# Skewed SBUF placement of the split weight buffers (projection, gate/up and down weights), with a smaller DMA scratch to make room

A Trainium2 kernel in raw Bass, reviewed for correctness before it was run.

## The reference

~~~python
import jax, jax.numpy as jnp
from jax import lax
import numpy as np
D_MODEL = 1024
BATCH = 1
SEQ = 1024
DEPTH = 1
HEAD_DIM = 64
N_Q_HEADS = D_MODEL // HEAD_DIM
N_KV_HEADS = N_Q_HEADS // 4
GQA_GROUP = N_Q_HEADS // N_KV_HEADS
ATTN_WIDTH = N_Q_HEADS * HEAD_DIM
KV_WIDTH = N_KV_HEADS * HEAD_DIM
WINDOW = 128
BLOCK = 128
CONV_WIDTH = D_MODEL
CONV_K = 3
D_FF = -(-8 * D_MODEL // (3 * 256)) * 256
SPLIT_SIZES = (ATTN_WIDTH, KV_WIDTH, KV_WIDTH, CONV_WIDTH, CONV_WIDTH, CONV_WIDTH, D_MODEL, D_MODEL)
IN_WIDTH = sum(SPLIT_SIZES)
SPLIT_POINTS = np.cumsum(SPLIT_SIZES)[:-1].tolist()
ALPHA = (2.0 * DEPTH) ** 0.25
BETA = (8.0 * DEPTH) ** -0.25
LN_EPS = 1e-5
NEG_INF = -1e30
kernel_name = "hybrid_shortconv_swa_sink_alibi_deepnorm"
def layer_norm(x, g, b):
    xf = x.astype(jnp.float32)
    mu = jnp.mean(xf, axis=-1, keepdims=True)
    var = jnp.mean(jnp.square(xf - mu), axis=-1, keepdims=True)
    y = (xf - mu) * lax.rsqrt(var + LN_EPS) * g.astype(jnp.float32) + b.astype(jnp.float32)
    return y.astype(x.dtype)
def alibi_slopes(n_heads):
    return np.array([2.0 ** (-8.0 * (i + 1) / n_heads) for i in range(n_heads)], dtype=np.float32)
def short_conv_mixer(b_gate, c_gate, h, conv_w):
    u = c_gate * h
    rhs = conv_w[:, None, :].astype(u.dtype)
    y = lax.conv_general_dilated(u, rhs, window_strides=(1,), padding=[(CONV_K - 1, 0)],
                                 dimension_numbers=('NWC', 'WIO', 'NWC'),
                                 feature_group_count=CONV_WIDTH)
    return b_gate * y
def sliding_window_attention(q, k, v, sinks):
    bsz, seq = q.shape[0], q.shape[1]
    nblk = seq // BLOCK
    qb = q.reshape(bsz, nblk, BLOCK, N_KV_HEADS, GQA_GROUP, HEAD_DIM)
    def band(t):
        tb = t.reshape(bsz, nblk, BLOCK, N_KV_HEADS, HEAD_DIM)
        prev = jnp.pad(tb[:, :-1], ((0, 0), (1, 0), (0, 0), (0, 0), (0, 0)))
        return jnp.concatenate([prev, tb], axis=2)
    kb, vb = band(k), band(v)
    scores = jnp.einsum('bnqkgd,bnskd->bnkgqs', qb, kb).astype(jnp.float32) * (HEAD_DIM ** -0.5)
    qi = np.arange(BLOCK)[:, None]
    kj = np.arange(2 * BLOCK)[None, :]
    dist = BLOCK + qi - kj
    in_window = (dist >= 0) & (dist < WINDOW)
    key_pos = (np.arange(nblk)[:, None] - 1) * BLOCK + np.arange(2 * BLOCK)[None, :]
    valid = in_window[None] & (key_pos >= 0)[:, None, :]
    slopes = alibi_slopes(N_Q_HEADS).reshape(N_KV_HEADS, GQA_GROUP)
    bias = -slopes[:, :, None, None] * np.abs(dist).astype(np.float32)[None, None]
    scores = jnp.where(valid[None, :, None, None], scores + bias, NEG_INF)
    sink = sinks.astype(jnp.float32).reshape(N_KV_HEADS, GQA_GROUP)[:, :, None, None]
    m = jnp.maximum(jnp.max(scores, axis=-1, keepdims=True), sink)
    p = jnp.exp(scores - m)
    probs = p / (jnp.sum(p, axis=-1, keepdims=True) + jnp.exp(sink - m))
    out = jnp.einsum('bnkgqs,bnskd->bnqkgd', probs.astype(v.dtype), vb)
    return out.reshape(bsz, seq, ATTN_WIDTH)
def setup_inputs(seed: int = 0) -> dict:
    key = jax.random.key(seed)
    ks = jax.random.split(key, 13)
    f32 = jnp.float32
    x = jax.random.normal(ks[0], (BATCH, SEQ, D_MODEL), f32)
    w_in = jax.random.normal(ks[1], (DEPTH, D_MODEL, IN_WIDTH), f32) * D_MODEL ** -0.5
    conv_w = jax.random.normal(ks[2], (DEPTH, CONV_K, CONV_WIDTH), f32) * CONV_K ** -0.5
    attn_sinks = jax.random.normal(ks[3], (DEPTH, N_Q_HEADS), f32) * 0.5
    w_out = jax.random.normal(ks[4], (DEPTH, D_MODEL, D_MODEL), f32) * (D_MODEL ** -0.5 * BETA)
    ln1_g = 1.0 + 0.02 * jax.random.normal(ks[5], (DEPTH, D_MODEL), f32)
    ln1_b = 0.02 * jax.random.normal(ks[6], (DEPTH, D_MODEL), f32)
    w_gate = jax.random.normal(ks[7], (DEPTH, D_MODEL, D_FF), f32) * D_MODEL ** -0.5
    w_up = jax.random.normal(ks[8], (DEPTH, D_MODEL, D_FF), f32) * D_MODEL ** -0.5
    w_down = jax.random.normal(ks[9], (DEPTH, D_FF, D_MODEL), f32) * (D_FF ** -0.5 * BETA)
    ln2_g = 1.0 + 0.02 * jax.random.normal(ks[10], (DEPTH, D_MODEL), f32)
    ln2_b = 0.02 * jax.random.normal(ks[11], (DEPTH, D_MODEL), f32)
    return {"x": x, "w_in": w_in, "conv_w": conv_w, "attn_sinks": attn_sinks, "w_out": w_out,
            "ln1_g": ln1_g, "ln1_b": ln1_b, "w_gate": w_gate, "w_up": w_up, "w_down": w_down,
            "ln2_g": ln2_g, "ln2_b": ln2_b}
def reference(x, w_in, conv_w, attn_sinks, w_out, ln1_g, ln1_b, w_gate, w_up, w_down, ln2_g, ln2_b):
    bsz, seq = x.shape[0], x.shape[1]
    for l in range(DEPTH):
        proj = jnp.einsum('bsd,de->bse', x, w_in[l])
        q, k, v, cb, cc, ch, g_conv, g_attn = jnp.split(proj, SPLIT_POINTS, axis=-1)
        y_conv = short_conv_mixer(cb, cc, ch, conv_w[l])
        y_attn = sliding_window_attention(q, k, v, attn_sinks[l])
        merged = jax.nn.sigmoid(g_conv) * y_conv + jax.nn.sigmoid(g_attn) * y_attn
        mix = jnp.einsum('bse,ed->bsd', merged, w_out[l])
        x = layer_norm(ALPHA * x + mix, ln1_g[l], ln1_b[l])
        hid = jax.nn.silu(jnp.einsum('bsd,df->bsf', x, w_gate[l])) * jnp.einsum('bsd,df->bsf', x, w_up[l])
        ffn = jnp.einsum('bsf,fd->bsd', hid, w_down[l])
        x = layer_norm(ALPHA * x + ffn, ln2_g[l], ln2_b[l])
    return x.reshape(bsz, seq, D_MODEL)
_drawn_inputs = setup_inputs
def setup_inputs(seed=0):
    import zlib
    import numpy as np
    out = dict(_drawn_inputs(seed))
    spreads = {}
    factors = {'attn_sinks': 7.906, 'ln2_g': 2.923, 'ln2_b': 2.83}
    for name, (base, spread) in spreads.items():
        noise = np.random.default_rng([zlib.crc32(name.encode()), seed]).standard_normal(out[name].shape)
        drawn = base * np.exp(spread * noise) if base else spread * noise
        out[name] = __import__('jax').numpy.asarray(drawn.astype(out[name].dtype))
    for name, factor in factors.items():
        out[name] = (out[name] * factor).astype(out[name].dtype)
    return out
~~~

## The kernel before

This version passed the check below.

Parts that the change does not touch are left out, as marked.

~~~python
from contextlib import ExitStack
import numpy as np
import concourse.bass as bass
from concourse import mybir
F32 = mybir.dt.float32
F32R = mybir.dt.float32r
ALU = mybir.AluOpType
ACT = mybir.ActivationFunctionType
AX_X = mybir.AxisListType.X
P = 128
D = 1024
S = 1024
DT = D // P
HALF = 512
HD = 64
NQ, NKV = 16, 4
G = NQ // NKV
NB = S // P
DFF = 2816
FT = DFF // P
NG = FT // 2
ALPHA = 2.0 ** 0.25
EPS = 1e-5
NEG = -1e30
SCALE = HD ** -0.5
COL_Q, COL_K, COL_V = 0, D, D + NKV * HD
COL_CB = COL_V + NKV * HD
COL_CC, COL_CH, COL_GC, COL_GA = (COL_CB + D * n for n in (1, 2, 3, 4))
PRO_TILES = 4
TILES = [("q", 0), ("q", 1), ("ga", 0), ("ga", 1)] + [(x, j) for j in (0, 1) for x in ("cc", "ch", "gc", "cb")]
PRO_UNITS = [(0, 0), (1, 0), (0, 1), (1, 1), (2, 0), (2, 1), (3, 0), (3, 1)]
NT = len(TILES)
IN_TILES = PRO_TILES + NKV * NT
OUT_TILES = 2 * DT
COLS = {"q": COL_Q, "ga": COL_GA, "cc": COL_CC, "ch": COL_CH, "cb": COL_CB, "gc": COL_GC}
def head_schedule():
    first = 4
    steps = []
    for u in range(2 * NT):
        v = u - first
        if v >= 2 and v % 2 == 0 and (v - 2) // 2 < NB:
            steps.append(("scores", (v - 2) // 2))
        steps.append(("unit", u))
        if v >= 3 and v % 2 == 1 and (v - 3) // 2 < NB:
            steps.append(("turn", (v - 3) // 2))
        if v >= 4 and v % 2 == 0 and (v - 4) // 2 < NB:
            steps.append(("values", (v - 4) // 2))
    return steps
STEPS = head_schedule()
WARM = [26, 4, 4, 4, 0]
LAST = [("unit", 0), ("rows", 0), ("unit", 1), ("silu", 0), ("rows", 1), ("unit", 2), ("rows", 2), ("unit", 3),
        ("silu", 1)] + [("rows", i) for i in range(3, NB)]
SOFT = 8
def turned(n, kb):
    return 0 if n == 0 else 2 * n - 1 + kb
NTURN = 2 * NB - 1
def build(nc, x, w_in, conv_w, sinks, w_out, ln1_g, ln1_b, w_gate, w_up, w_down, ln2_g, ln2_b, out):
    ctx = ExitStack()
    with ctx:
        def sem(name):
            return ctx.enter_context(nc.semaphore(name))
        def sb(stack, name, shape, dt=F32):
            return stack.enter_context(nc.sbuf_tensor(name, shape, dt))
        act_hi = sb(ctx, "act_hi", [P, DT, S], F32R)
        act_lo = sb(ctx, "act_lo", [P, DT, S], F32R)
        res = sb(ctx, "res", [P, DT, S])
        raw = sb(ctx, "raw", [P, 2, DT, P])
        w_hi = sb(ctx, "w_hi", [P, 2, DT, P], F32R)
        w_lo = sb(ctx, "w_lo", [P, 2, DT, P], F32R)
        ident = sb(ctx, "ident", [P, P])
        mean_of = sb(ctx, "mean_of", [P, P])
        cw = sb(ctx, "cw", [P, DT, 3])
        snk = sb(ctx, "snk", [P, NQ])
        lng = sb(ctx, "lng", [P, DT])
        lnb = sb(ctx, "lnb", [P, DT])
        std = sb(ctx, "std", [P, NB // 2])
        inv = sb(ctx, "inv", [P, NB // 2])
        eps = sb(ctx, "eps", [P, 1])
        bn = sb(ctx, "bn", [P, 2, 2, 6])
        mv = sb(ctx, "mv", [P, 2, 2])
        neg_mean = sb(ctx, "neg_mean", [P, 2])
        std2 = sb(ctx, "std2", [P, 2])
        inv2 = sb(ctx, "inv2", [P, 2])
        sb(ctx, "line_up", [P, 120])
        with ExitStack() as st:
            q_st = sb(st, "q_st", [P, G, S], F32R)
            pt_hi = sb(st, "pt_hi", [P, 2, G * P], F32R)
            pt_lo = sb(st, "pt_lo", [P, 2, G * P], F32R)
            prob = sb(st, "prob", [P, G, 2 * P])
            ks_hi = sb(st, "ks_hi", [P, S], F32R)
            ks_lo = sb(st, "ks_lo", [P, S], F32R)
            vs = sb(st, "vs", [P, NB, 2 * HD], F32R)
            bias = sb(st, "bias", [P, G, 2 * P])
            negdist = sb(st, "negdist", [P, 2 * P])
            mask = sb(st, "mask", [P, 2 * P])
            ccs = sb(st, "ccs", [P, S])
            tga = sb(st, "tga", [P, 2, S])
            slope = sb(st, "slope", [P, G])
            snkc = sb(st, "snkc", [P, G])
            cwc = sb(st, "cwc", [P, 2, 3])
            u_pad = sb(st, "u_pad", [P, 2 + S])
            yc = sb(st, "yc", [P, S])
            tgc = sb(st, "tgc", [P, S])
            o_lo = sb(st, "o_lo", [HD, G * P])
            o_sum = sb(st, "o_sum", [P, 2, P])
            mx = sb(st, "mx", [P, G])
            neg_m = sb(st, "neg_m", [P, G])
            sink_d = sb(st, "sink_d", [P, G])
            sink_e = sb(st, "sink_e", [P, G])
            rsum = sb(st, "rsum", [P, G])
            rden = sb(st, "rden", [P, G])
        with ExitStack() as st:
            xs = sb(st, "xs", [P, NB, D])
        late = ctx.enter_context(ExitStack())
        with ExitStack() as st:
            acc = sb(st, "acc", [P, HALF])
            sq_acc = sb(st, "sq_acc", [P, 2, HALF])
            sq = sb(st, "sq", [P, 2, HALF])
        ln2_rows = sb(late, "ln2_rows", [P, 2, D])
        sb(late, "spare", [P, HALF])
        raw_b = sb(late, "raw_b", [P, 2, DT, P])
        with ExitStack() as st:
            m_hi, m_lo = [], []
            for h in range(2):
                m_hi.append(sb(st, f"m_hi{h}", [P, DT, HALF], F32R))
                m_lo.append(sb(st, f"m_lo{h}", [P, DT, HALF], F32R))
        with ExitStack() as st:
            w_hi_b = sb(st, "w_hi_b", [P, 2, DT, P], F32R)
            w_lo_b = sb(st, "w_lo_b", [P, 2, DT, P], F32R)
            wd_hi = sb(st, "wd_hi", [P, 2, D], F32R)
            wd_lo = sb(st, "wd_lo", [P, 2, D], F32R)
            raw_d = sb(st, "raw_d", [P, 2, D])
            hid_hi = sb(st, "hid_hi", [P, 2, S], F32R)
            hid_lo = sb(st, "hid_lo", [P, 2, S], F32R)
            tanh_g = sb(st, "tanh_g", [P, 2, HALF])
            hid = sb(st, "hid", [P, 2, HALF])
        ps = ctx.enter_context(nc.psum_tensor("ps", [P, 8, HALF], F32))
        SCORE, TURN, OUT = 3, 5, 7
        scores_ps = ps[:, SCORE:SCORE + 2, :].rearrange("p b (g k) -> p (b g) k", k=2 * P)
        x_in = [sem(f"x_in{i}") for i in range(NB)]
        params_in = sem("params_in")
        w_in_s = [sem(f"w_landed{i}") for i in range(2)]
        tables = sem("tables")
        x_turned, x_hi_s, x_lo_s = sem("x_turned"), sem("x_hi_done"), sem("x_lo_done")
        w_hi_s, w_lo_s = sem("w_hi_done"), sem("w_lo_done")
        unit_s = sem("unit_done")
        k_copied, v_copied, v_turned, v_kept = sem("k_copied"), sem("v_copied"), sem("v_turned"), sem("v_kept")
        prep_act, prep_dve = sem("head_prep_act"), sem("head_prep_dve")
        q_hi_s, q_lo_s = sem("q_hi_done"), sem("q_lo_done")
        ga_s, cc_s, gc_s = sem("ga_tanh_done"), sem("cc_copied"), sem("gc_tanh_done")
        conv_s = sem("conv_step")
        scores_s, soft_s, exp_s = sem("scores_done"), sem("softmax_step"), sem("exp_done")
        turn_s, pt_hi_s, pt_lo_s = sem("probs_turned"), sem("pt_hi_done"), sem("pt_lo_done")
        values_s, olo_s, o_s = sem("values_done"), sem("o_lo_copied"), sem("o_step")
        merge_s = sem("merge_done")
        m_hi_s, m_lo_s, xsum_s = sem("m_hi_done"), sem("m_lo_done"), sem("x_sum_done")
        out_s, res_s = sem("out_unit_done"), sem("res_tile_done")
        acc_s, cen_s, sq_s = sem("channel_sum_step"), sem("centred"), sem("squared")
        even_s, odd_s, stat_s = sem("even_squares_step"), sem("odd_squares_step"), sem("stat_done")
        std_s, inv_s, norm_s = sem("std_done"), sem("inverse_done"), sem("normalised")
        n_hi_s, n_lo_s, scaled_s = sem("norm_hi_done"), sem("norm_lo_done"), sem("residual_scaled")
        fw_in = [sem(f"ffn_w_landed{i}") for i in range(6)]
        fw_hi_s, fw_lo_s = sem("ffn_w_hi_done"), sem("ffn_w_lo_done")
        f_s, d_s = sem("gate_up_unit_done"), sem("down_unit_done")
        silu_s, hid_s, add_s = sem("silu_act_step"), sem("hidden_step"), sem("down_added")
        rows_in = sem("ln2_rows_in")
        ot_s, bn_s, std2_s, inv2_s = sem("rows_turned"), sem("row_stats_step"), sem("row_std_done"), sem("row_inverse_done")
        rcen_s, rgam_s, rout_s = sem("rows_centred"), sem("rows_scaled"), sem("rows_done")
        last_s = sem("last_half_row_done")
        stored = [sem(f"stored{i}") for i in range(4)]
        block = ctx.enter_context(nc.Block())
        def half(h):
            return slice(h * HALF, (h + 1) * HALF)
        def blk(n):
            return slice(n * P, (n + 1) * P)
        def fp(ap):
            return ap.bitcast(F32)
        def unit_bank(u):
            return u % 3
        def consumed(k, u):
            kind, j = TILES[u // 2]
            h = u % 2
            if kind == "q":
                return q_lo_s, 8 * k + 4 * j + 2 * h + 2
            if kind == "ga":
                return ga_s, 4 * k + 2 * j + h + 1
            if kind == "cc":
                return cc_s, 4 * k + 2 * j + h + 1
            if kind == "gc":
                return gc_s, 4 * k + 2 * j + h + 1
            return conv_s, 24 * k + 12 * j + (4 * h + 1 if kind == "ch" else 11 + h)
        def ffn_raw(s):
            return raw_b[:, s] if s < 2 else raw[:, s - 2] if s < 4 else raw_d[:, s - 4]
        def ffn_hi(s):
            return w_hi_b[:, s] if s < 2 else w_hi[:, s - 2] if s < 4 else wd_hi[:, s - 4]
        def ffn_lo(s):
            return w_lo_b[:, s] if s < 2 else w_lo[:, s - 2] if s < 4 else wd_lo[:, s - 4]
        def out_slot(v):
            return 4 + v % 2 if v in (10, 11, 14, 15) else 2 + v % 2
        def out_slot_free(v):
            return v - 1 if v < 10 else DT if v < 12 else v - 3
        def out_hi(v):
            hi = ffn_hi(out_slot(v))
            return hi if v not in (10, 11, 14, 15) else hi.rearrange("p (t c) -> p t c", c=P)
        def out_lo(v):
            lo = ffn_lo(out_slot(v))
            return lo if v not in (10, 11, 14, 15) else lo.rearrange("p (t c) -> p t c", c=P)
        OB = 4
        MEAN, VAR, INV = 6, 7, 5
        ROW_BANKS = [4, 6, 4, 6, 0, 2, 4, 6]
        def row_out(i):
            return raw_b[:, i % 4].rearrange("p t c -> p (t c)") if i % 4 < 2 else raw_d[:, i % 4 - 2]
        def row_banks(i):
            return ps[:, ROW_BANKS[i]:ROW_BANKS[i] + 2, :]
        @block.sync
        def _(sp):
            def load_w(tile_slot, w, col):
                src = w[0, :, bass.ds(col, P)].rearrange("(t p) c -> p t c", p=P)
                sp.dma_start(raw[:, tile_slot], src).then_inc(w_in_s[tile_slot], 16)
            for i in range(NB):
                sp.dma_start(xs[:, i, :], x[0, blk(i), :]).then_inc(x_in[i], 16)
                if i in (0, 3):
                    load_w(i // 3, w_in, COL_V + P * (i // 3))
            with nc.allow_non_contiguous_dma(reason="per-channel parameters, loaded once"):
                sp.dma_start(snk[:], sinks[0:1, :].partition_broadcast(P)).then_inc(params_in, 16)
                for t in range(3):
                    sp.dma_start(cw[:, :, t], conv_w[0, t].rearrange("(m p) -> p m", p=P)).then_inc(params_in, 16)
                for dst, src in ((lng, ln1_g), (lnb, ln1_b)):
                    sp.dma_start(dst[:], src[0].rearrange("(m p) -> p m", p=P)).then_inc(params_in, 16)
            for t in (2, 3):
                sp.wait_ge(w_lo_s, t - 1)
                load_w(t % 2, w_in, COL_K + P * (t - 2))
            with sp.Fori(0, NKV) as k:
                for i, (kind, j) in enumerate(TILES):
                    sp.wait_ge(w_lo_s, k * NT + (PRO_TILES + i - 1))
                    load_w(i % 2, w_in, k * (2 * P) + (COLS[kind] + P * j))
            def load_ffn(g, s):
                if s < 4:
                    w = (w_gate, w_up)[s % 2]
                    src = w[0, :, bass.ds(g * (2 * P) + P * (s // 2), P)].rearrange("(t p) c -> p t c", p=P)
                else:
                    src = w_down[0, bass.ds(g * (2 * P) + P * (s - 4), P), :]
                sp.dma_start(ffn_raw(s), src).then_inc(fw_in[s], 16)
            for v in range(OUT_TILES):
                sp.wait_ge(w_lo_s, IN_TILES + v - 1)
                load_w(v % 2, w_out, P * (v % DT))
                if v == DT:
                    sp.wait_ge(merge_s, 2 * NKV)
                    load_ffn(0, 0)
                    load_ffn(0, 1)
            for s in (2, 3):
                sp.wait_ge(w_lo_s, IN_TILES + OUT_TILES - 3 + s)
                load_ffn(0, s)
            sp.wait_ge(out_s, OUT_TILES)
            load_ffn(0, 4)
            load_ffn(0, 5)
            with sp.Fori(1, NG) as g:
                for s in range(6):
                    sp.wait_ge(fw_lo_s, g * 6 + (s - 5))
                    load_ffn(g, s)
            sp.wait_ge(scaled_s, 2 * DT)
            for n, row in enumerate((ln2_g, ln2_b)):
                sp.dma_start(ln2_rows[:, n, :], row[0:1, :].partition_broadcast(P)).then_inc(rows_in, 16)
            for i in range(NB - 1):
                sp.wait_ge(rout_s, i + 1)
                sp.dma_start(out[0, blk(i), :], row_out(i)).then_inc(stored[i % 4], 16)
            i = NB - 1
            for b, half_done in enumerate((rout_s, last_s)):
                sp.wait_ge(half_done, NB if b == 0 else 1)
                sp.dma_start(out[0, blk(i), half(b)], row_out(i)[:, half(b)]).then_inc(stored[i % 4], 16)
            for i in range(4):
                sp.wait_ge(stored[i], 16 * (NB // 4 + (i == 3)))
        @block.gpsimd
        def _(pool):
            pool.memset(ident[:], 0.0).then_inc(tables, 1)
            pool.wait_ge(tables, 1)
            pool.affine_select(out=ident[:], in_=ident[:], compare_op=ALU.not_equal, fill=1.0, base=0,
                               pattern=[[-1, P]], channel_multiplier=1).then_inc(tables, 1)
            pool.memset(mean_of[:], 1.0 / D).then_inc(tables, 1)
            pool.memset(eps[:], EPS).then_inc(tables, 1)
            pool.memset(u_pad[:, 0:2], 0.0).then_inc(tables, 1)
            pool.iota(negdist[:], pattern=[[1, 2 * P]], base=-P, channel_multiplier=-1,
                      allow_small_or_imprecise_dtypes=True).then_inc(tables, 1)
            pool.memset(mask[:], 0.0).then_inc(tables, 1)
            pool.wait_ge(tables, 7)
            pool.affine_select(out=mask[:], in_=mask[:], compare_op=ALU.is_ge, fill=NEG, base=P,
                               pattern=[[-1, 2 * P]], channel_multiplier=1).then_inc(tables, 1)
            pool.wait_ge(tables, 8)
            pool.affine_select(out=mask[:], in_=mask[:], compare_op=ALU.is_ge, fill=NEG, base=-1,
                               pattern=[[1, 2 * P]], channel_multiplier=-1).then_inc(tables, 1)
            for g in range(G):
                pool.memset(slope[:, g:g + 1], float(np.float32(2.0 ** (-8.0 * (g + 1) / NQ)))).then_inc(tables, 1)
            def low_part(count, slot):
                pool.wait_ge(w_hi_s, count)
                pool.tensor_tensor(w_lo[:, slot], raw[:, slot], fp(w_hi[:, slot]), ALU.subtract).then_inc(w_lo_s, 1)
            for t in range(6):
                low_part(t + 1, t % 2)
            def merge(k, h):
                pool.wait_ge(conv_s, k * 24 + (23 + h))
                pool.wait_ge(o_s, k * (3 * NB) + (3 * NB // 2) * (h + 1))
                both = res[:, bass.ds(k * 2, 2), half(h)]
                pool.tensor_tensor(both, both, tga[:, :, half(h)], ALU.add).then_inc(merge_s, 1)
            with pool.Fori(0, NKV) as k:
                for i in range(NT):
                    low_part(k * NT + (6 + i + 1), i % 2)
                    if i == NT - 2:
                        merge(k, 0)
                merge(k, 1)
            def ffn_low_part(g, s):
                pool.wait_ge(fw_hi_s, g * 6 + (s + 1))
                pool.tensor_tensor(ffn_lo(s), ffn_raw(s), fp(ffn_hi(s)), ALU.subtract).then_inc(fw_lo_s, 1)
            def channel_sum(q, m):
                if m == 0:
                    return
                pool.wait_ge(res_s, OB + DT * q + m + 1)
                first = res[:, 0, half(q)] if m == 1 else acc[:]
                if m == 1:
                    if q:
                        pool.wait_ge(stat_s, 1)
                else:
                    pool.wait_ge(acc_s, 7 * q + m - 1)
                pool.tensor_tensor(acc[:], first, res[:, m, half(q)], ALU.add).then_inc(acc_s, 1)
            def even_squares(q):
                for m in (2, 4, 6):
                    pool.wait_ge(sq_s, 8 * q + m + 1)
                    if m > 2:
                        pool.wait_ge(even_s, 3 * q + m // 2 - 1)
                    pool.tensor_tensor(sq_acc[:, 0], sq_acc[:, 0], sq[:, 0], ALU.add).then_inc(even_s, 1)
            def out_low_part(v):
                pool.wait_ge(w_hi_s, IN_TILES + v + 1)
                pool.tensor_tensor(out_lo(v), raw[:, v % 2], fp(out_hi(v)), ALU.subtract).then_inc(w_lo_s, 1)
# ... lines 332 to 365 left out
        def _(act):
            def high_part(landed, slot, free, count):
                act.wait_ge(w_in_s[slot], landed)
                if free is not None:
                    act.wait_ge(free, count)
                act.activation(w_hi[:, slot], raw[:, slot], ACT.Copy).then_inc(w_hi_s, 1)
            def x_high(i):
                act.wait_ge(x_turned, i + 1)
# ... lines 374 to 802 left out
            dve.wait_ge(rgam_s, NB + 1)
            dve.tensor_tensor(last, last, ln2_rows[:, 1, half(1)], ALU.add).then_inc(last_s, 1)
        @block.tensor
        def _(pe):
            def product(bank, w_h, w_l, a_hi, a_lo, tiles, ready=None):
                for t in range(tiles):
                    if ready is not None:
                        ready(t)
                    pe.matmul(bank, w_h(t), a_hi(t), start=(t == 0), stop=False)
                    pe.matmul(bank, w_h(t), a_lo(t), start=False, stop=False)
                    last = pe.matmul(bank, w_l(t), a_hi(t), start=False, stop=(t == tiles - 1))
                return last
            def project(slot, h, bank, ready=None):
                return product(ps[:, bank, :], lambda t: w_hi[:, slot, t], lambda t: w_lo[:, slot, t],
                               lambda t: act_hi[:, t, half(h)], lambda t: act_lo[:, t, half(h)], DT, ready)
            pe.wait_ge(tables, 2)
            def warm_up(n):
                for _ in range(n):
                    pe.transpose(ps[:, 3, 0:P], ident[:], ident[:])
            def turn_x(i):
                st, cg = i // 2, i % 2
                pe.wait_ge(x_in[st], 16)
                if i >= 4:
                    pe.wait_ge(x_lo_s, i - 3)
                for c in range(4):
                    last = pe.transpose(ps[:, 4 + i % 4, blk(c)], xs[:, st, blk(4 * cg + c)], ident[:])
                last.then_inc(x_turned, 1)
            def turn_v(i):
                pe.wait_ge(v_copied, i + 1)
                if i >= 2:
                    pe.wait_ge(v_kept, 2 * (i - 1))
                for b in range(4):
                    last = pe.transpose(ps[:, 3 + i % 2, blk(b)], yc[:, (i % 2) * HALF + b * P:(i % 2) * HALF + (b + 1) * P],
                                        ident[:])
                last.then_inc(v_turned, 1)
            def weave(at, ready=None):
                def hook(t):
                    if ready is not None:
                        ready(t)
                    if t in at:
                        at[t]()
                return hook
            warm_up(WARM[0])
            for i in range(8):
                turn_x(i)
                if i % 2:
                    warm_up(WARM[1 + i // 2])
            turns = [{4: lambda: turn_x(8), 5: lambda: turn_x(9), 7: lambda: turn_x(10)},
                     {0: lambda: turn_x(11), 2: lambda: turn_x(12), 3: lambda: turn_x(13),
                      5: lambda: turn_x(14), 6: lambda: turn_x(15)}]
            for n, (t, h) in enumerate(PRO_UNITS):
                pe.wait_ge(w_lo_s, t + 1)
                if n >= 3:
                    if n - 3 < 4:
                        pe.wait_ge(v_copied, n - 2)
                    else:
                        pe.wait_ge(k_copied, 4 * (n - 6))
                hook = weave(turns[n] if n < 2 else {},
                             (lambda c: pe.wait_ge(x_lo_s, 7 + c // 4)) if n == 0 else None)
                if n > 0:
                    pe.wait_ge(x_lo_s, 16 if h else 8)
                project(t % 2, h, unit_bank(n + 1), hook).then_inc(unit_s, 1)
                if 1 <= n < 5:
                    turn_v(n - 1)
            pe.wait_ge(k_copied, 8)
            with pe.Fori(0, NKV) as k:
                for step, n in STEPS:
                    if step == "unit":
                        if n % 2 == 0:
                            pe.wait_ge(w_lo_s, k * NT + (PRO_TILES + n // 2 + 1))
                        if n in (1, 2):
                            pe.wait_ge(k_copied, 8 + 4 * n)
                        if n == 2:
                            pe.wait_ge(prep_dve, k * 9 + 1)
                        if n >= 3:
                            pe.wait_ge(*consumed(k, n - 3))
                        project((n // 2) % 2, n % 2, unit_bank(n)).then_inc(unit_s, 1)
                    elif step == "scores":
                        if n == 0:
                            pe.wait_ge(prep_dve, k * 9 + 2)
                            pe.wait_ge(q_lo_s, k * 8 + 8)
                        else:
                            pe.wait_ge(soft_s, k * (SOFT * NB) + (SOFT * (n - 1) + 1))
                        keys = slice(max(n - 1, 0) * P, (n + 1) * P)
                        for g in range(G):
                            dst = scores_ps[:, g, (P if n == 0 else 0):]
                            pe.matmul(dst, q_st[:, g, blk(n)], ks_hi[:, keys], start=True, stop=False)
                            last = pe.matmul(dst, q_st[:, g, blk(n)], ks_lo[:, keys], start=False, stop=True)
                        last.then_inc(scores_s, 1)
                    elif step == "turn":
                        pe.wait_ge(soft_s, k * (SOFT * NB) + (SOFT * n + SOFT))
                        if n:
                            pe.wait_ge(pt_lo_s, k * NTURN + turned(n, 0))
                        for kb in range(1 if n == 0 else 0, 2):
                            for g in range(G):
                                last = pe.transpose(ps[:, TURN + kb, blk(g)], prob[:, g, blk(kb)], ident[:])
                            last.then_inc(turn_s, 1)
                    else:
                        pe.wait_ge(pt_lo_s, k * NTURN + (turned(n, 1) + 1))
                        if n:
                            pe.wait_ge(o_s, k * (3 * NB) + (3 * (n - 1) + 2))
                        kbs = [1] if n == 0 else [0, 1]
                        for kb in kbs:
                            for part in (pt_hi, pt_lo):
                                last = pe.matmul(ps[:, OUT, :], vs[:, n - 1 + kb, :], part[:, kb],
                                                 start=(kb == kbs[0] and part is pt_hi),
                                                 stop=(kb == 1 and part is pt_lo))
                        last.then_inc(values_s, 1)
                pe.wait_ge(gc_s, k * 4 + 4)
                pe.wait_ge(conv_s, k * 24 + 23)
                pe.wait_ge(o_s, k * (3 * NB) + (3 * NB - 1))
            def mean(q):
                pe.wait_ge(acc_s, 7 * (q + 1))
                pe.matmul(ps[:, MEAN, :], mean_of[:], acc[:], start=True, stop=True).then_inc(stat_s, 1)
            def variance(q):
                pe.wait_ge(even_s, 3 * (q + 1))
                pe.wait_ge(odd_s, 3 * (q + 1))
                for b in range(4):
                    for part in range(2):
                        last = pe.matmul(ps[:, VAR, b:b + 1], sq_acc[:, part, blk(b)], mean_of[:, 0:1],
                                         start=(part == 0), stop=(part == 1))
                last.then_inc(stat_s, 1)
            def spread(q):
                pe.wait_ge(inv_s, q + 1)
                for b in range(4):
                    last = pe.matmul(ps[:, INV, blk(b)], inv[:, b:b + 1].broadcast_to([P, P]), ident[:],
                                     start=True, stop=True)
                last.then_inc(stat_s, 1)
            def project_out(h, v, w, bank, at={}):
                pe.wait_ge(w_lo_s, v + (IN_TILES + 1))
                pe.wait_ge(res_s, v + 1)
                return product(ps[:, bank, :], lambda t: out_hi(w)[:, t], lambda t: out_lo(w)[:, t],
                               lambda t: m_hi[h][:, t], lambda t: m_lo[h][:, t], DT,
                               weave(at, lambda t: pe.wait_ge(m_lo_s, DT * h + t + 1))).then_inc(out_s, 1)
            with pe.Fori(0, DT // OB) as i:
                for e in range(OB):
                    project_out(0, i * OB + e, e, e)
            for v in range(DT, 2 * DT):
                project_out(1, v, v, v % OB, {DT + 1: {0: lambda: mean(0)}, DT + 3: {7: lambda: variance(0)},
                                              DT + 4: {4: lambda: spread(0)}}.get(v, {}))
            def gate_up(g, h, s, ready=None):
                if h == 0:
                    pe.wait_ge(fw_lo_s, g * 6 + (s + 1))
                w_h, w_l = ffn_hi(s), ffn_lo(s)
                product(ps[:, s, :], lambda t: w_h[:, t], lambda t: w_l[:, t],
                        lambda t: act_hi[:, t, half(h)], lambda t: act_lo[:, t, half(h)], DT,
                        ready).then_inc(f_s, 1)
            def down(g, h, m):
                v = h * DT + m
                if m == 0:
                    pe.wait_ge(fw_lo_s, g * 6 + 6)
                    pe.wait_ge(hid_s, g * 12 + 6 * (h + 1))
                if v >= 4:
                    pe.wait_ge(add_s, g * 16 + (v - 3))
                product(ps[:, 4 + v % 4, :], lambda t: wd_hi[:, t, blk(m)], lambda t: wd_lo[:, t, blk(m)],
                        lambda t: hid_hi[:, t, half(h)], lambda t: hid_lo[:, t, half(h)], 2).then_inc(d_s, 1)
            head_hooks = {0: {5: lambda: mean(1)}, 2: {1: lambda: variance(1), 6: lambda: spread(1)}}
            for s in range(4):
                pe.wait_ge(res_s, OUT_TILES + s + 1)
                gate_up(0, 0, s, weave(head_hooks.get(s, {}),
                                       (lambda t: pe.wait_ge(n_lo_s, t + 1)) if s == 0 else None))
            def second_half(g, s):
                pe.wait_ge(hid_s, g * 12 + (3 * (s // 2) + 1 + s % 2))
                gate_up(g, 1, s, (lambda t: pe.wait_ge(n_lo_s, DT + t + 1)) if s == 0 else None)
            with pe.Fori(0, NG - 1) as g:
                for s in range(4):
                    second_half(g, s)
                for h in range(2):
                    for m in range(DT):
                        down(g, h, m)
                for s in range(4):
                    pe.wait_ge(hid_s, g * 12 + (6 + 3 * (s // 2) + 1 + s % 2))
                    gate_up(g + 1, 0, s)
                pe.wait_ge(add_s, g * 16 + 2 * DT)
            def last_rows(i):
                g = NG - 1
                pe.wait_ge(hid_s, g * 12 + 6 * (i // 4 + 1))
                if i == 0:
                    pe.wait_ge(fw_lo_s, g * 6 + 6)
                if ROW_BANKS[i] in ROW_BANKS[:i]:
                    pe.wait_ge(rcen_s, max(j for j in range(i) if ROW_BANKS[j] == ROW_BANKS[i]) + 1)
                for b in range(2):
                    bank = row_banks(i)[:, b]
                    for c in range(4):
                        pe.matmul(bank[:, blk(c)], res[:, 4 * b + c, blk(i)], ident[:], is_transpose=True,
                                  start=(c == 0), stop=False)
                    for t in range(2):
                        pe.matmul(bank, hid_hi[:, t, blk(i)], wd_hi[:, t, half(b)], start=False, stop=False)
                        pe.matmul(bank, hid_hi[:, t, blk(i)], wd_lo[:, t, half(b)], start=False, stop=False)
                        last = pe.matmul(bank, hid_lo[:, t, blk(i)], wd_hi[:, t, half(b)], start=False, stop=(t == 1))
                    last.then_inc(ot_s, 1)
            for step, n in LAST:
                if step == "unit":
                    second_half(NG - 1, n)
                elif step == "rows":
                    last_rows(n)
_INS = ["x", "w_in", "conv_w", "attn_sinks", "w_out", "ln1_g", "ln1_b", "w_gate", "w_up", "w_down", "ln2_g", "ln2_b"]
def kernel(**inputs):
    import concourse.bacc as bacc
    from concourse.bass_utils import run_bass_kernel_spmd
    nc = bacc.Bacc("TRN2", target_bir_lowering=False, num_devices=1)
    arrays, args = {}, []
    for name in _INS:
        a = np.ascontiguousarray(inputs[name])
        arrays[f"in_{name}"] = a
        args.append(nc.dram_tensor(f"in_{name}", a.shape, mybir.dt.from_np(a.dtype), kind="ExternalInput").ap())
    out = nc.dram_tensor("out", (1, S, D), F32, kind="ExternalOutput").ap()
    build(nc, *args, out)
    r = run_bass_kernel_spmd(nc, [arrays], core_ids=[0])
    return r.results[0]["out"]
~~~

## The change

The high and low weight parts are moved to chosen byte offsets, and their two slots are set apart by a chosen gap, so that weight reads start at different SBUF positions. A helper `sb_apart` allocates a rounded-up tensor and returns a view of the same shape as before. The FFN region grows, so the builder's dynamic DMA scratch is cut to 8192 bytes. The arithmetic, the semaphores and the engine programs stay as they were.

~~~diff
--- before.py
+++ after.py
@@ -60,14 +60,20 @@
         def sem(name):
             return ctx.enter_context(nc.semaphore(name))
         def sb(stack, name, shape, dt=F32):
             return stack.enter_context(nc.sbuf_tensor(name, shape, dt))
+        def sb_apart(stack, name, first, between):
+            room = -(-(2 * DT * P + (first + 2 * between) // 4) // P) * P
+            whole = sb(stack, name, [P, room], F32R)
+            slot = DT * P + between // 4
+            both = whole[:, first // 4:first // 4 + 2 * slot]
+            return both.rearrange("p (s r) -> p s r", s=2)[:, :, 0:DT * P].rearrange("p s (t c) -> p s t c", c=P)
         act_hi = sb(ctx, "act_hi", [P, DT, S], F32R)
         act_lo = sb(ctx, "act_lo", [P, DT, S], F32R)
         res = sb(ctx, "res", [P, DT, S])
         raw = sb(ctx, "raw", [P, 2, DT, P])
-        w_hi = sb(ctx, "w_hi", [P, 2, DT, P], F32R)
-        w_lo = sb(ctx, "w_lo", [P, 2, DT, P], F32R)
+        w_hi = sb_apart(ctx, "w_hi", 64, 64)
+        w_lo = sb_apart(ctx, "w_lo", 64, 64)
         ident = sb(ctx, "ident", [P, P])
         mean_of = sb(ctx, "mean_of", [P, P])
         cw = sb(ctx, "cw", [P, DT, 3])
         snk = sb(ctx, "snk", [P, NQ])
@@ -124,12 +130,12 @@
             for h in range(2):
                 m_hi.append(sb(st, f"m_hi{h}", [P, DT, HALF], F32R))
                 m_lo.append(sb(st, f"m_lo{h}", [P, DT, HALF], F32R))
         with ExitStack() as st:
-            w_hi_b = sb(st, "w_hi_b", [P, 2, DT, P], F32R)
-            w_lo_b = sb(st, "w_lo_b", [P, 2, DT, P], F32R)
-            wd_hi = sb(st, "wd_hi", [P, 2, D], F32R)
-            wd_lo = sb(st, "wd_lo", [P, 2, D], F32R)
+            w_hi_b = sb_apart(st, "w_hi_b", 256, 448)
+            w_lo_b = sb_apart(st, "w_lo_b", 256, 448)
+            wd_hi = sb_apart(st, "wd_hi", 16, 0).rearrange("p s t c -> p s (t c)")
+            wd_lo = sb_apart(st, "wd_lo", 16, 0).rearrange("p s t c -> p s (t c)")
             raw_d = sb(st, "raw_d", [P, 2, D])
             hid_hi = sb(st, "hid_hi", [P, 2, S], F32R)
             hid_lo = sb(st, "hid_lo", [P, 2, S], F32R)
             tanh_g = sb(st, "tanh_g", [P, 2, HALF])
@@ -999,9 +1005,9 @@
 _INS = ["x", "w_in", "conv_w", "attn_sinks", "w_out", "ln1_g", "ln1_b", "w_gate", "w_up", "w_down", "ln2_g", "ln2_b"]
 def kernel(**inputs):
     import concourse.bacc as bacc
     from concourse.bass_utils import run_bass_kernel_spmd
-    nc = bacc.Bacc("TRN2", target_bir_lowering=False, num_devices=1)
+    nc = bacc.Bacc("TRN2", target_bir_lowering=False, num_devices=1, dynamic_dma_scratch_size=8192)
     arrays, args = {}, []
     for name in _INS:
         a = np.ascontiguousarray(inputs[name])
         arrays[f"in_{name}"] = a
~~~

## The check

The check is the build for the chip, then a run in the instruction-level simulator with its race detector on. The run must end, and the outputs must be finite and agree with the reference within bounds. The ways it can end:

A. it passes
B. a data race: two accesses to the same memory (SBUF, PSUM or DRAM) that nothing orders, a PSUM bank conflict among them
C. a semaphore race: a wait that different increments can meet, or an increment or clear that is not ordered with a wait and can change what the wait sees
D. deadlock or hang: instructions wait on each other for ever, whether the build finds the cycle, the simulator stops, or the run times out
E. NaN or inf turns up in an output or on the way
F. wrong values: finite, but they differ from the reference by more than the check allows
G. a read of memory that was never written or still holds another tile's data, or an access out of bounds
H. the build refuses the kernel: no space, an operand or instruction that the hardware rules do not allow, or a check of the builder such as low-precision accumulation
I. the chip stops the program with an error

## The review, before the run

All offsets below are bytes per partition.

**View arithmetic (safe).** For `w_hi` and `w_lo`, `room` is 2176 floats and the slot step is 1040. The view covers floats 16 to 2096.
- `w_hi_b` and `w_lo_b` have room 2432, step 1136, and cover 64 to 2336.
- `wd_hi` and `wd_lo` have room 2176 and cover 4 to 2052.
- All views are in bounds, and each slot is a contiguous run of 1024 floats. The `(t c)` merge, `out_hi`'s rearrange and the bitcasts therefore hold. Start offsets are multiples of 16 bytes, so fp32 alignment holds.
- The gaps are never read.

**Capacity (probably safe).** The permanent tensors end at 125952, counting small tensors padded to 32 bytes, which makes `line_up` round to 1024. The FFN stage ends 88064 above that, at 214016. This exceeds 208 KiB (212992), the space left by a 16 KiB scratch, but fits in 216 KiB. The visible DMAs are issued from `sp`, so a smaller software descriptor scratch should not matter.

**Permanent buffers.** `w_hi` and `w_lo` each grow by 512. Everything after them shifts together, so the head stage, `xs`, `acc`/`sq` and `ln2_rows`/`raw_b` keep their relative overlays.

**FFN stage over the `m_hi`/`m_lo` stage (least trusted).** These two `ExitStack` blocks start at the same address, just past `raw_b`, at offset 18432 from the stage base. The merged activations are unchanged:
- `m_hi0` 18432–34816
- `m_lo0` 34816–51200
- `m_hi1` 51200–67584
- `m_lo1` 67584–83968

Before the change, `w_hi_b` and `w_lo_b` filled `m_hi0` exactly, and `wd_hi` and `wd_lo` filled `m_lo0` exactly. After it:
- `w_hi_b` 18432–28160, `w_lo_b` 28160–37888
- `wd_hi` 37888–46592, `wd_lo` 46592–55296
- `wd_lo` slot 0 data 46608–50704, slot 1 data 50704–54800

Slot 1 of `wd_lo` now covers 51200–54800 of `m_hi1`. That is all of channel tile t=0 and 388 of the 512 columns of t=1.

This slot is used before the FFN. `out_slot(v)` returns `4 + v % 2` for v in (10, 11, 14, 15). So `out_low_part(11)` and `out_low_part(15)` on the pool engine write `ffn_lo(5)`, which is `wd_lo[:, 1]`.

The reuse condition is `out_slot_free(v)`: `DT` for v = 10 and 11, meaning `out_s` ≥ 8, and `v - 3` = 12 for v = 15. `out_s` ≥ 8 says that the half-0 units have finished with `m_hi0` and `m_lo0`. It says nothing about `m_hi1`.

The tensor engine reads `m_hi[1][:, t]` in `project_out(1, v, ...)` for v = 8 to 15. Pool waits only `w_hi_s` ≥ `IN_TILES + 12` before writing low part 11. No visible wait orders that write after the t=0 and t=1 reads of units 8, 9 and 10. The write for v = 15 has the same trouble with units 12 to 14.

The left-out ACT and DVE code cannot rescue this. Unit 11 needs `out_lo(11)` and `m_hi1` tile 0 live together, in the same bytes. Even if the race went unreported, units 11 to 15 would find weight residues in place of the activations for t=0 and t=1.

**Other moved overlaps.**
- `w_lo_b` slot 1 (32960–37056) enters `m_lo0`, which the same half-0 units free together with `m_hi0`. This is safe if its writer waits `out_s` ≥ 8, as the old overlay already needed.
- `wd_hi` and `wd_lo` slot 0 stay inside `m_lo0`, so they are safe under `out_s` ≥ 8.
- `raw_d` (55296–63488) lies in `m_hi1`; its load waits `out_s` ≥ `OUT_TILES`, so it is safe.
- `hid_hi`, `hid_lo` and `tanh_g` are filled from gate/up results, which the tensor engine issues after the last output projection. `hid` lies past `m_lo1`. All are safe.

**Semaphores, PSUM, numerics.** No count, bank or operation changes, so there is no new deadlock or semaphore ambiguity.

The race detector should report pool's write against the tensor engine's read before any output comparison.

Chances: A 2%, B 78%, C 1%, D 1%, E 1%, F 12%, G 1%, H 4%, I 0%.

Forecast: B.

## The result

The version failed with a data race.

~~~text
RaceCondition: Single-core race (core 0)
WRITE(wd_lo) without proper synchronization with prior op READ(m_hi1) which is PE instruction #3472, but this WRITE is only synchronized with PE instructions through #3422.
Prior Instruction I-3975 :  PE Matmult wait:S[m_lo_done]>=9 out=[dt.float32@ps_set+1024:[[4096, 128], [1, 512]]] in=[dt.float32r@m_hi1_set:[[4096, 128], [1, 512]], dt.float32r@wd_hi_set+4:[[2176, 128], [1, 128]]] start_tensor_calc=True stop_tensor_calc=False tile_size=(128, 128) tile_position=(0, 0) 
Current Instruction I-451 :  PL TensorTensor wait:S[w_hi_done]>=64 out=[dt.float32r@wd_lo_set+1028:[[2176, 128], [1, 1024]]] in=[dt.float32@raw_set+1024:[[2048, 128], [1, 1024]], dt.float32@wd_hi_set+1028:[[2176, 128], [1, 1024]]] op=AluOpType.subtract  update:S[w_lo_done]++1
~~~

## The repair

A later version passed the same check. Against the failing version:

~~~diff
--- before.py
+++ after.py
@@ -55,45 +55,44 @@
     return 0 if n == 0 else 2 * n - 1 + kb
 NTURN = 2 * NB - 1
 def build(nc, x, w_in, conv_w, sinks, w_out, ln1_g, ln1_b, w_gate, w_up, w_down, ln2_g, ln2_b, out):
     ctx = ExitStack()
     with ctx:
         def sem(name):
             return ctx.enter_context(nc.semaphore(name))
         def sb(stack, name, shape, dt=F32):
             return stack.enter_context(nc.sbuf_tensor(name, shape, dt))
-        def sb_apart(stack, name, first, between):
-            room = -(-(2 * DT * P + (first + 2 * between) // 4) // P) * P
-            whole = sb(stack, name, [P, room], F32R)
+        def sb_apart(name, first, between):
+            whole = sb(ctx, name, [P, 2 * DT * P + P], F32R)
             slot = DT * P + between // 4
-            both = whole[:, first // 4:first // 4 + 2 * slot]
-            return both.rearrange("p (s r) -> p s r", s=2)[:, :, 0:DT * P].rearrange("p s (t c) -> p s t c", c=P)
+            both = whole[:, first // 4:first // 4 + 2 * slot].rearrange("p (s r) -> p s r", s=2)
+            return both[:, :, 0:DT * P].rearrange("p s (t c) -> p s t c", c=P)
         act_hi = sb(ctx, "act_hi", [P, DT, S], F32R)
         act_lo = sb(ctx, "act_lo", [P, DT, S], F32R)
         res = sb(ctx, "res", [P, DT, S])
         raw = sb(ctx, "raw", [P, 2, DT, P])
-        w_hi = sb_apart(ctx, "w_hi", 64, 64)
-        w_lo = sb_apart(ctx, "w_lo", 64, 64)
+        w_hi = sb_apart("w_hi", 64, 64)
+        w_lo = sb_apart("w_lo", 192, 128)
         ident = sb(ctx, "ident", [P, P])
         mean_of = sb(ctx, "mean_of", [P, P])
         cw = sb(ctx, "cw", [P, DT, 3])
         snk = sb(ctx, "snk", [P, NQ])
         lng = sb(ctx, "lng", [P, DT])
         lnb = sb(ctx, "lnb", [P, DT])
         std = sb(ctx, "std", [P, NB // 2])
         inv = sb(ctx, "inv", [P, NB // 2])
         eps = sb(ctx, "eps", [P, 1])
         bn = sb(ctx, "bn", [P, 2, 2, 6])
         mv = sb(ctx, "mv", [P, 2, 2])
         neg_mean = sb(ctx, "neg_mean", [P, 2])
         std2 = sb(ctx, "std2", [P, 2])
         inv2 = sb(ctx, "inv2", [P, 2])
-        sb(ctx, "line_up", [P, 120])
+        sb(ctx, "line_up", [P, 120 + 64])
         with ExitStack() as st:
             q_st = sb(st, "q_st", [P, G, S], F32R)
             pt_hi = sb(st, "pt_hi", [P, 2, G * P], F32R)
             pt_lo = sb(st, "pt_lo", [P, 2, G * P], F32R)
             prob = sb(st, "prob", [P, G, 2 * P])
             ks_hi = sb(st, "ks_hi", [P, S], F32R)
             ks_lo = sb(st, "ks_lo", [P, S], F32R)
             vs = sb(st, "vs", [P, NB, 2 * HD], F32R)
             bias = sb(st, "bias", [P, G, 2 * P])
@@ -125,22 +124,22 @@
         ln2_rows = sb(late, "ln2_rows", [P, 2, D])
         sb(late, "spare", [P, HALF])
         raw_b = sb(late, "raw_b", [P, 2, DT, P])
         with ExitStack() as st:
             m_hi, m_lo = [], []
             for h in range(2):
                 m_hi.append(sb(st, f"m_hi{h}", [P, DT, HALF], F32R))
                 m_lo.append(sb(st, f"m_lo{h}", [P, DT, HALF], F32R))
         with ExitStack() as st:
-            w_hi_b = sb_apart(st, "w_hi_b", 256, 448)
-            w_lo_b = sb_apart(st, "w_lo_b", 256, 448)
-            wd_hi = sb_apart(st, "wd_hi", 16, 0).rearrange("p s t c -> p s (t c)")
-            wd_lo = sb_apart(st, "wd_lo", 16, 0).rearrange("p s t c -> p s (t c)")
+            w_hi_b = sb(st, "w_hi_b", [P, 2, DT, P], F32R)
+            w_lo_b = sb(st, "w_lo_b", [P, 2, DT, P], F32R)
+            wd_hi = sb(st, "wd_hi", [P, 2, D], F32R)
+            wd_lo = sb(st, "wd_lo", [P, 2, D], F32R)
             raw_d = sb(st, "raw_d", [P, 2, D])
             hid_hi = sb(st, "hid_hi", [P, 2, S], F32R)
             hid_lo = sb(st, "hid_lo", [P, 2, S], F32R)
             tanh_g = sb(st, "tanh_g", [P, 2, HALF])
             hid = sb(st, "hid", [P, 2, HALF])
         ps = ctx.enter_context(nc.psum_tensor("ps", [P, 8, HALF], F32))
         SCORE, TURN, OUT = 3, 5, 7
         scores_ps = ps[:, SCORE:SCORE + 2, :].rearrange("p b (g k) -> p (b g) k", k=2 * P)
         x_in = [sem(f"x_in{i}") for i in range(NB)]
@@ -1000,19 +999,19 @@
             for step, n in LAST:
                 if step == "unit":
                     second_half(NG - 1, n)
                 elif step == "rows":
                     last_rows(n)
 _INS = ["x", "w_in", "conv_w", "attn_sinks", "w_out", "ln1_g", "ln1_b", "w_gate", "w_up", "w_down", "ln2_g", "ln2_b"]
 def kernel(**inputs):
     import concourse.bacc as bacc
     from concourse.bass_utils import run_bass_kernel_spmd
-    nc = bacc.Bacc("TRN2", target_bir_lowering=False, num_devices=1, dynamic_dma_scratch_size=8192)
+    nc = bacc.Bacc("TRN2", target_bir_lowering=False, num_devices=1)
     arrays, args = {}, []
     for name in _INS:
         a = np.ascontiguousarray(inputs[name])
         arrays[f"in_{name}"] = a
         args.append(nc.dram_tensor(f"in_{name}", a.shape, mybir.dt.from_np(a.dtype), kind="ExternalInput").ap())
     out = nc.dram_tensor("out", (1, S, D), F32, kind="ExternalOutput").ap()
     build(nc, *args, out)
     r = run_bass_kernel_spmd(nc, [arrays], core_ids=[0])
     return r.results[0]["out"]
~~~

## Which parts matter

Each of these was run through the same check:

- only the part of the repair at lines 90 to 90 (from `sb(ctx, "line_up", [P, 120])`) of the failing version: failed with a data race, as before
- only the part of the repair at lines 134 to 137 (from `w_hi_b = sb_apart(st, "w_hi_b", 256, 448)`) of the failing version: passed the check
- only the part of the repair at lines 1009 to 1009 (from `nc = bacc.Bacc("TRN2", target_bir_lowering=False, num_devices=1, dynam`) of the failing version: was refused by the build ("AssertionError: ran out of SBUF while allocating tensor hid (dt.float32[128, 2, 512]); need 4096B, have 2912B (base=226432, top=229344) /   line 1016, in kernel: build(nc, *args, out) /   line 142, in build: hid = sb(st, "hid", [P, 2, HALF])")

## Why

The fault is a byte overlap. It comes from the four `sb_apart` lines for `w_hi_b`, `w_lo_b`, `wd_hi` and `wd_lo`. That FFN block and the `m_hi`/`m_lo` block start at the same address, just past `raw_b`. Offsets here are in bytes per partition from that address.

The four `m_` tensors are 16384 each, so `m_hi1` starts at 32768. Before the change the four weight tensors were 8192 each and ended at 32768. They therefore covered only `m_hi0` and `m_lo0`, the operands of the half-0 output units.

After the change `w_hi_b` and `w_lo_b` are 2432 floats each (9728 bytes), and `wd_hi` and `wd_lo` are 2176 floats each (8704 bytes). `wd_lo` now spans 28160 to 36864. Its slot 1 begins 1028 floats in, at 32272, and ends at 36368. The last 3600 bytes of slot 1 lie in `m_hi1`: all 512 columns of t=0 and 388 of t=1.

The FFN slots are borrowed early. `out_slot` returns `4 + v % 2` for v in (10, 11, 14, 15), so `out_low_part(11)` writes `wd_lo[:, 1]`. `IN_TILES` is 4 + 4·12 = 52, and `pool.wait_ge(w_hi_s, IN_TILES + v + 1)` gives 64 at v = 11. The tool's writer waits `S[w_hi_done]>=64` and writes `wd_lo_set+1028`, so it is that instruction.

The reader uses `wd_hi_set+4` (slot 0) and `m_hi1_set` at tile 0, writes bank 2 (`ps_set+1024`), and waits `S[m_lo_done]>=9`. That fits v = 10, with 10 % 4 = 2. Unit 14 has the same operands, but it comes after unit 11, which waits for the low part of v = 11.

The reuse rule is `DT if v < 12`, that is, eight finished output units. This frees the half-0 operands and says nothing of units 8 to 10, which read `m_hi1`. The numbers agree if only matmuls are counted: unit 8 has 24, unit 9 has 24 plus one from `mean(0)`, and 3472 − 49 − 1 = 3422, the last matmul of unit 7. The ACT lines that apply the rule are left out, so this fit is an inference.

The runs of parts decide the cure. Lines 134 to 137 alone, which bring back the plain `sb` allocations, passed. `wd_lo` then ends at 32768 again, so the bytes are disjoint from `m_hi1`. This removes the conflict and does not merely quiet the detector. That run kept `dynamic_dma_scratch_size=8192` and the first `w_hi`/`w_lo` placement, so neither caused the race.

The `line_up` line alone failed with the race as before. It shifts both blocks together, so it cannot separate them. Removing the scratch argument alone was refused by the build: `hid` needs 4096 bytes and has 2912. The smaller scratch only paid for the larger buffers. The new `w_lo` offsets and the rewritten helper have nothing to do with the race. `w_hi` and `w_lo` still occupy 2176 floats each.

`out_low_part(15)` writes the same slot and by the same reasoning would conflict with later units. The message printed shows one report, so that conflict was not seen. Keeping the skew and moving the FFN block to its own space, or tightening the waits, was also not run. Later waits alone could not suffice: unit 11 needs its low weights and `m_hi1` tile 0 at the same time, in the same bytes.

## On a chip

It would do harm on a chip: the pool engine's weight residues and the half-1 activations occupy the same SBUF bytes, so output units 11 and 15, which need both at once, would multiply overwritten data whatever the timing. This rests on the code's layout and on the Trainium skill's architecture overview, which says engines run in parallel and unsynchronised access to the same memory is a real hazard; no chip run is shown.

## The review in hindsight

The review named the cause and chose the right letter. The deciding step was to recompute the FFN stage's offsets against the `m_` stage: "Slot 1 of `wd_lo` now covers 51200–54800 of `m_hi1`." It then joined this to `out_slot` (who writes that slot before the FFN) and to `out_slot_free` (what the writer had waited for). The tool's writer, reader and address all match that prediction.

It also saw that unit 11 needs both contents alive together, so no wait in the left-out code could have saved the layout.

One small flaw did not affect the forecast. The capacity figure put the end 1024 bytes past the space left by the default scratch. The refused build shows a shortfall of 4096 − 2912 = 1184, so the reckoned end and the reckoned space were together off by 160 bytes. The relative offsets, which the argument needed, were not.

## What to carry to other kernels

When buffers in one scope reuse the bytes of another scope, padding one of them can move the later buffers of its scope against the old tenants. Recompute each start and end against the tensors underneath. Then check that each early writer's wait covers the readers and writers of every tensor it now touches, not just of those it used to touch. If one step needs both tenants at once, the layout has to change: here, restoring the old sizes alone passed.
